# A change to a kernel

A Trainium2 kernel in Tile for eight cores. Each change is traced through the code before it is run; then its result is given, and at the end why.

## The inputs

From the reference program:

~~~python
D_MODEL = 1024
BATCH = 1
SEQ = 512
DEPTH = 2
LRU_WIDTH = D_MODEL
LRU_BLOCKS = 8
LRU_BLOCK = LRU_WIDTH // LRU_BLOCKS
CONV_WIDTH = 4
LRU_C = 8.0
FOX_HEADS = 16
FOX_HEAD_DIM = D_MODEL // FOX_HEADS
FOX_WIDTH = FOX_HEADS * FOX_HEAD_DIM
FOX_BLOCK = 128
MLSTM_HEADS = 8
MLSTM_HEAD_DIM = D_MODEL // MLSTM_HEADS
MLSTM_WIDTH = MLSTM_HEADS * MLSTM_HEAD_DIM
MLSTM_CHUNK = 64
N_BRANCHES = 3
PEER_HEADS = 8
PEER_TOPK = 16
N_KEYS = 128
N_EXPERTS = N_KEYS * N_KEYS
PEER_QDIM = 256
PEER_HALF = PEER_QDIM // 2
PEER_BLOCK = 64
NORM_EPS = 1e-6
IN_SIZES = (LRU_WIDTH, 3 * FOX_WIDTH, FOX_HEADS, 3 * MLSTM_WIDTH, 2 * MLSTM_HEADS, MLSTM_WIDTH, N_BRANCHES * D_MODEL)
IN_COLS = LRU_WIDTH + 3 * FOX_WIDTH + FOX_HEADS + 3 * MLSTM_WIDTH + 2 * MLSTM_HEADS + MLSTM_WIDTH + N_BRANCHES * D_MODEL
kernel_name = 'hybrid_rglru_fox_mlstm_peer'
~~~

The reference program's inputs, by name, type and shape, before any split over the cores:

~~~text
x: bfloat16 [1, 512, 1024]
norm1_w: bfloat16 [2, 1024]
w_in: bfloat16 [2, 1024, 11296]
lru_conv_w: bfloat16 [2, 4, 1024]
lru_conv_b: bfloat16 [2, 1024]
lru_wa: bfloat16 [2, 8, 128, 128]
lru_ba: bfloat16 [2, 1024]
lru_wx: bfloat16 [2, 8, 128, 128]
lru_bx: bfloat16 [2, 1024]
lru_lambda: bfloat16 [2, 1024]
fox_fgate_b: bfloat16 [2, 16]
mlstm_igate_b: bfloat16 [2, 8]
mlstm_fgate_b: bfloat16 [2, 8]
mlstm_norm_w: bfloat16 [2, 1024]
merge_gate_b: bfloat16 [2, 3072]
w_br_lru: bfloat16 [2, 1024, 1024]
w_br_fox: bfloat16 [2, 1024, 1024]
w_br_mlstm: bfloat16 [2, 1024, 1024]
w_out: bfloat16 [2, 1024, 1024]
norm2_w: bfloat16 [2, 1024]
peer_wq: bfloat16 [2, 1024, 2048]
peer_subkeys1: bfloat16 [2, 128, 128]
peer_subkeys2: bfloat16 [2, 128, 128]
peer_u: bfloat16 [2, 16384, 1024]
peer_v: bfloat16 [2, 16384, 1024]
final_norm_w: bfloat16 [1024]
~~~

## The kernel

This version passes the check below. Parts that the changes do not touch are left out, as marked.

~~~python
from contextlib import ExitStack
import concourse.bass as bass
from concourse import mybir
from concourse.kernels.custom_comms.mesh import tile_mesh_allgather_device, tile_mesh_alltoall_device
BF = mybir.dt.bfloat16
F16 = mybir.dt.float16
F32 = mybir.dt.float32
U32 = mybir.dt.uint32
ALU = mybir.AluOpType
AF = mybir.ActivationFunctionType
AX = mybir.AxisListType
G8 = [list(range(8))]
EPS = 1e-6
NEG = -3.0e38
C3 = ("core_a", "core_b", "hbm")
def input_shard_spec():
    return {
        "lru_conv_w": (None, None, C3),
        "lru_conv_b": (None, C3),
        "lru_wa": (None, C3, None, None),
        "lru_ba": (None, C3),
        "lru_wx": (None, C3, None, None),
# ... lines 23 to 31 left out
def kernel(tc, ins, outs):
    nc = tc.nc
    V, A, PE, GP, SP = nc.vector, nc.scalar, nc.tensor, nc.gpsimd, nc.sync
    pid = SP.partition_id()
    pidv = V.partition_id()
    NLE, EXPT, GELU = "natural_log_exp_and_others", "exp_and_others", "gelu_apprx_tanh_and_others"
    HF = [slice(0, 32), slice(32, 64)]
    with (
        tc.sbuf_pool(name="const", bufs=1) as cp,
        tc.sbuf_pool(name="wts", bufs=1) as wp,
        tc.sbuf_pool(name="act", bufs=1) as ap_,
        tc.psum_pool(name="ps", bufs=4) as pp,
        tc.manual_schedule(engines={mybir.EngineType.PE, mybir.EngineType.Activation}),
    ):
        def mm_ps(name, dt=F32):
            return pp.tile([128, 512 if dt == F32 else 1024], dt, name=name, tag="mm")
        def sm_ps(name, dt=F32):
            return pp.tile([128, 512 if dt == F32 else 1024], dt, name=name, tag="sm")
        TWO = ("E1", "P", "PT")
        def tl(name, shape, dt, tag):
            return ap_.tile(list(shape), dt, name=name, tag=tag, bufs=2 if tag in TWO else 1)
        def big(name, shape=(128, 8, 1024), dt=BF):
            return wp.tile(list(shape), dt, name=name, tag="big", bufs=5)
        def after(dma, inst):
            tc.add_manual_dep(dma.ins, inst.ins.name,
                              mybir.DependencyInfo(mybir.DependencyClass.Sync, mybir.DependencyReason.SCHED_ONLY),
                              reason="order")
        def preload(s):
            A.preload_act_table_set(s)
        preload(NLE)
        xin = big("xin", (128, 2, 4, 1024), BF)
        x_sb = xin[:, 0]
        xs = xin[:, 1].bitcast(F16)
        for i in range(4):
            SP.dma_start(out=x_sb[:, i, :], in_=ins["x"][0, i * 128:(i + 1) * 128, :])
        xo = tl("xo", [64, 1024], BF, "Et")
        for h in range(2):
            SP.dma_start(out=xo[HF[h], :], in_=ins["x"][0, bass.ds(256 * h + pid * 32, 32), :])
        rows = cp.tile([128, 128], BF, name="rows")
        V.memset(rows[:], 0.0)
# ... lines 72 to 74 left out
        SEG = dict(lru=0, fq=1024, fk=2048, fv=3072, mq=4112, mk=5136, mv=6160, mo=7200,
                   g0=8224, g1=9248, g2=10272)
        WO = {s: i * 128 for i, s in enumerate(("lru", "fq", "fk", "mq", "mk", "mo", "g0", "g1", "g2", "fv", "mv", "g"))}
        def load_win(l):
            wt = wp.tile([128, 8 * 1568], BF, name=f"win{l}", tag="win")
# ... lines 80 to 85 left out
            wgl = cp.tile([128, 8, 32], BF, name=f"wgl{l}", tag="wgl")
            def ld(s):
                SP.dma_start(out=v[s], in_=wl[:, :, bass.ds(SEG[s] + pid * 128, 128)])
# ... lines 89 to 110 left out
        gbb = cp.tile([128, 2], BF, name="gbb")
# ... lines 112 to 118 left out
        identh = cp.tile([128, 128], F16, name="identh")
        identb = cp.tile([128, 128], BF, name="identb")
        identf = cp.tile([128, 128], F32, name="identf")
# ... lines 122 to 125 left out
        onesb = cp.tile([128, 128], BF, name="onesb")
        V.memset(onesb[:], 1.0)
        maskb = cp.tile([128, 128], F16, name="maskb")
# ... lines 129 to 131 left out
        mask01 = cp.tile([128, 128], F16, name="mask01")
# ... lines 133 to 135 left out
        iota = cp.tile([128, 128], F16, name="iota")
        GP.iota(iota[:], pattern=[[1, 128]], base=0, channel_multiplier=0,
                allow_small_or_imprecise_dtypes=True)
        sel = cp.tile([128, 16, 8, 16], F16, name="sel")
# ... lines 140 to 142 left out
        self_ = cp.tile([128, 3, 128], F32, name="selrows")
# ... lines 144 to 148 left out
        selcol = cp.tile([128, 2], F32, name="selcol")
# ... lines 150 to 153 left out
        one11 = cp.tile([128, 1], F32, name="one11")
        V.memset(one11[:], 1.0)
        epsc = cp.tile([128, 1], F32, name="epsc")
        V.memset(epsc[:], EPS)
        tiny = cp.tile([128, 1], F32, name="tiny")
        V.memset(tiny[:], 1e-37)
        ones256 = onesb[:, 0:1].broadcast_to([128, 256])
        PTV = (0, 2, 3)
        def bass_pair(t, base):
            return [t[:, base:base + 128], t[:, base + 256:base + 384]]
        ssq = cp.tile([128, 12], F32, name="ssq")
# ... lines 165 to 175 left out
        cols = cp.tile([128, 128], F32, name="cols")
# ... lines 177 to 196 left out
        gb = cp.tile([128, 2], F32, name="gb")
        V.tensor_copy(gb[:], gbb[:])
        half = cp.tile([128, 16], F32, name="half")
# ... lines 200 to 206 left out
        lamt = cp.tile([128, 12], F32, name="lamt")
# ... lines 208 to 213 left out
        kk = cp.tile([128, 4], F32, name="kk")
        V.tensor_scalar(kk[:, 0:2], lamt[:, 8:10], 4.0, None, ALU.mult)
        V.tensor_scalar(kk[:, 2:4], lamt[:, 8:10], -4.0, None, ALU.mult)
        tsel = cp.tile([128, 16], F32, name="tsel")
        V.tensor_reduce(tsel[:], sel[:, :, :, 0], axis=AX.X, op=ALU.add)
        tselh = cp.tile([128, 16], F16, name="tselh")
        V.tensor_copy(tselh[:], tsel[:])
        hmask = cp.tile([128, 8], F32, name="hmask")
        V.tensor_reduce(hmask[:], sel[:, :, :, 0].rearrange("p t h -> p h t"), axis=AX.X, op=ALU.add)
        xT = cp.tile([128, 8, 64], F32, name="xT")
        def own_x():
            xop = sm_ps("xop", BF)
            for k in range(8):
                PE.transpose(xop[:, k * 64:(k + 1) * 64], xo[:, k * 128:(k + 1) * 128], identb[0:64, 0:64])
            V.tensor_copy(xT[:].rearrange("p k t -> p (k t)"), xop[:, 0:512])
        class Rms:
            def __init__(self, wcol, out, sl=slice(0, 64)):
                self.wcol, self.out, self.sl, self.n = wcol, out, sl, sl.stop - sl.start
            def pre(self):
                n, sl = self.n, self.sl
                self.sq = tl("sq", [128, 8, 64], BF, "mhh")
                A.activation(self.sq[:, :, 0:n], xT[:, :, sl], AF.Square)
                self.xw = tl("xw", [128, 8, 64], F32, "mh")
                V.tensor_tensor(self.xw[:, :, 0:n], xT[:, :, sl], self.wcol.unsqueeze(2).broadcast_to([128, 8, n]),
                                ALU.mult)
            def mm(self):
                n = self.n
                ps = sm_ps("rms")
                for k in range(8):
                    PE.matmul(ps[:, 0:n], lhsT=onesb[:], rhs=self.sq[:, k, 0:n], start=(k == 0), stop=(k == 7))
                rs = tl("rs", [128, 2, 64], F32, "rs")
                A.activation(rs[:, 0, 0:n], ps[:, 0:n], AF.Ln, bias=epsc[:], scale=1.0 / 1024)
                A.activation(rs[:, 1, 0:n], rs[:, 0, 0:n], AF.Exp, scale=-0.5)
                V.tensor_tensor(self.out, self.xw[:, :, 0:n], rs[:, 1:2, 0:n].broadcast_to([128, 8, n]), ALU.mult)
        UT = wp.tile([128, 16, 8, 128], BF, name="UT")
        def load_u(l, i):
            return SP.dma_start(out=UT[:, i].rearrange("p k e -> p (k e)"),
                                in_=ins["peer_u"][l][i * 128:(i + 1) * 128, :])
        class Ustream:
            def __init__(self):
                self.i = 0
            def go(self, n):
                for _ in range(n):
                    i = self.i
                    if i >= 16:
                        return
                    utp = mm_ps("utp", BF)
                    for k in range(8):
                        PE.transpose(utp[:, k * 128:(k + 1) * 128], UT[:, i, k, :], identb[:])
                    (V.tensor_copy if i % 2 == 0 else A.copy)(UT[:, i].rearrange("p k e -> p (k e)"), utp[:])
                    self.i += 1
        class Mixer:
            def __init__(self, l, w, xnT):
                self.l, self.w, self.xnT = l, w, xnT
                self.first = None
                self.scr = big(f"scr{l}", (128, 4096), F32)
                self.grow = self.scr[:, 0:2048].rearrange("p (j t) -> p j t", j=4)
                self.gz = self.grow[:, 1, :]
                self.lr = self.grow
                self.negc = self.scr[:, 2048:3072].rearrange("p (j t) -> p j t", j=2)
                self.Mb = self.scr[:, 3072:3584]
                self.og = self.scr[:, 3584:4096]
                self.zp = tl("zp", [128, 515], F32, "zp")
                V.memset(self.zp[:, 0:3], 0.0)
                self.lrx = tl("lrx", [128, 512], F32, "lrx")
                self.fqT = tl("fqT", [128, 512], F16, "fqT")
                self.fkT = tl("fkT", [128, 512], F16, "fkT")
                self.mqT = tl("mqT", [128, 512], F16, "mqT")
                self.mkT = tl("mkT", [128, 512], F16, "mkT")
                self.vx = tl("vx", [128, 4, 257], F16, "vx")
                V.memset(self.vx[:, :, 256:257], 1.0)
                self.xc = tl("xc", [128, 512], F32, "xc")
                self.xch = tl("xch", [128, 512], F16, "E1")
                self.yb = tl("yb", [128, 4, 128], F16, "E1")
                self.snd = tl("snd", [128, 8, 6, 64], F16, "A8")
                self.fst = tl("fst", [128, 4, 3, 2], F32, "fst")
                self.ss = tl("ss", [128, 2, 512], F32, "D4")
                self.col = tl("col", [128, 4, 5], F32, "col")
                self.Em = tl("Em", [128, 1280], F16, "C4")
                self.mst = tl("mst", [128, 4, 12], F32, "mst")
                self.mh = None
                self.mr = tl("mr", [128, 8], F32, "mr")
                self.mhh = None
                self.P, self.PT, self.sp, self.op = {}, {}, {}, {}
            def proj(self, seg, h):
                ps = mm_ps("proj")
                for k in range(8):
                    m = PE.matmul(ps[:, 0:256], lhsT=self.w[seg][:, k, :], rhs=self.xnT[:, k, 256 * h:256 * h + 256],
                                  start=(k == 0), stop=(k == 7))
                    if h == 1 and self.first is None:
                        self.first = m
                return ps[:, 0:256]
            def hs(self, h):
                return slice(256 * h, 256 * h + 256)
            def p_lru(self, h):
                A.copy(self.zp[:, 3 + 256 * h:259 + 256 * h], self.proj("lru", h))
            def p_g(self, h):
                A.activation(self.gz[:, self.hs(h)], self.proj("g", h), AF.Identity, bias=gb[:, self.l:self.l + 1])
            def p_fq(self, h):
                A.activation(self.fqT[:, self.hs(h)], self.proj("fq", h), AF.Copy, scale=0.125)
            def p_fk(self, h):
                V.tensor_copy(self.fkT[:, self.hs(h)], self.proj("fk", h))
            def p_mq(self, h):
                A.activation(self.mqT[:, self.hs(h)], self.proj("mq", h), AF.Copy, scale=128.0 ** -0.5)
            def p_mk(self, h):
                V.tensor_copy(self.mkT[:, self.hs(h)], self.proj("mk", h))
            def p_v(self, i):
                vps = mm_ps("vps")
                for k in range(8):
                    PE.matmul(vps[:, 0:256], lhsT=self.xnT[:, k, i * 128:(i + 1) * 128], rhs=self.w["v"][:, k, :],
                              start=(k == 0), stop=(k == 7))
                V.tensor_copy(self.vx[:, i, 0:256], vps[:, 0:256])
            def slot(self, s, h):
                return self.snd[:, :, s, HF[h]]
            def tok(self, apx):
                return apx.rearrange("p (r j) -> p r j", r=8)
            def p_gate(self, b, h):
                A.activation(self.slot(3 + b, h), self.tok(self.proj(f"g{b}", h)), AF.Tanh, bias=hgb(self.l, b), scale=0.5)
            def p_og(self, h):
                og = self.og[:, self.hs(h)]
                A.activation(og, self.proj("mo", h), AF.Tanh, scale=0.5)
                V.tensor_scalar(og, og, 1.0, hnw(self.l), ALU.add, ALU.mult)
            def g_chain(self, h):
                g, hs = self.grow, self.hs(h)
                gz = self.gz[:, hs]
                t = self.og[:, hs]
                A.activation(t, gz, AF.Abs)
                A.activation(t, t, AF.Exp, scale=-1.0)
                A.activation(t, t, AF.Ln, bias=one11[:])
                V.scalar_tensor_tensor(t, gz, 0.0, t, ALU.min, ALU.subtract)
                V.tensor_tensor_scan(g[:, 3, hs], ones256, t, 0.0 if h == 0 else g[:, 3, 255:256], ALU.mult, ALU.add)
            def g_fix(self, h):
                hs = self.hs(h)
                V.tensor_copy(self.grow[96:97, 3, hs], self.gz[96:97, hs])
            def conv(self, h):
                l, zp, hs = self.l, self.zp, self.hs(h)
                xc = self.xc[:, hs]
                o = 256 * h
                V.tensor_scalar(xc, zp[:, 3 + o:259 + o], cw(l, 3), cvec(0, l), ALU.mult, ALU.add)
                for k in range(3):
                    V.scalar_tensor_tensor(xc, zp[:, k + o:k + o + 256], cw(l, k), xc, ALU.mult, ALU.add)
            def lru_gates(self, h):
                hs = self.hs(h)
                A.copy(self.xch[:, hs], self.xc[:, hs])
                rp = self.rp = mm_ps("rp")
                PE.matmul(rp[:, 0:256], lhsT=self.w["wa"], rhs=self.xch[:, hs], start=True, stop=True)
                PE.matmul(rp[:, 256:512], lhsT=self.w["wx"], rhs=self.xch[:, hs], start=True, stop=True)
            def lru_act(self, h):
                l, hs, lr, rp = self.l, self.hs(h), self.lr, self.rp
                t3, l0, l1, l2 = self.lrx[:, hs], lr[:, 0, hs], lr[:, 1, hs], lr[:, 2, hs]
                A.activation(l0, rp[:, 0:256], AF.Tanh, bias=hba(l), scale=0.5)
                A.activation(l1, rp[:, 256:512], AF.Tanh, bias=hbx(l), scale=0.5)
                A.activation(l2, l0, AF.Exp, bias=kk[:, 2 + l:3 + l], scale=kk[:, 2 + l:3 + l])
                A.activation(l0, l0, AF.Tanh, bias=kk[:, l:l + 1], scale=kk[:, l:l + 1])
                V.tensor_tensor(t3, l2, l2, ALU.mult)
                V.scalar_tensor_tensor(t3, t3, 1.0, l0, ALU.add, ALU.mult)
                V.scalar_tensor_tensor(l1, l1, 1.0, self.xc[:, hs], ALU.add, ALU.mult)
            def lru_end(self, h):
                hs, lr, t3 = self.hs(h), self.lr, self.lrx[:, self.hs(h)]
                A.activation(t3, t3, AF.Ln, bias=tiny[:])
                A.activation(t3, t3, AF.Exp, scale=0.5)
                V.scalar_tensor_tensor(lr[:, 1, hs], lr[:, 1, hs], 0.5, t3, ALU.mult, ALU.mult)
                V.tensor_tensor_scan(lr[:, 0, hs], lr[:, 2, hs], lr[:, 1, hs], 0.0 if h == 0 else lr[:, 0, 255:256],
                                     ALU.mult, ALU.add)
            def lru_out(self, h):
                A.copy(self.slot(0, h), self.tok(self.lr[:, 0, self.hs(h)]))
            def m_eps(self, h):
                hs = self.hs(h)
                eps_ = sm_ps("eps_")
                PE.matmul(eps_[:, 0:256], lhsT=self_[:, 2, :], rhs=self.grow[:, 3, hs], start=True, stop=True)
                V.tensor_tensor_scan(self.Mb[:, hs], ones256, eps_[:, 0:256], 0.0 if h == 0 else self.Mb[:, 255:256],
                                     ALU.mult, ALU.max)
            def m_col(self, h):
                colp = sm_ps("colp")
                for jj in range(2):
                    j = 2 * h + jj
                    PE.matmul(colp[:, 4 * jj:4 * jj + 2], lhsT=self.grow[:, 3, j * 128:(j + 1) * 128], rhs=selcol[:],
                              start=True, stop=True)
                    PE.matmul(colp[:, 4 * jj + 2:4 * jj + 3], lhsT=self.Mb[0:1, j * 128:(j + 1) * 128], rhs=one11[0:1, :],
                              start=True, stop=True)
                c = self.col[:, 2 * h:2 * h + 2, :]
                V.tensor_copy(c[:, :, 0:3], colp[:, 0:8].rearrange("p (j x) -> p j x", j=2)[:, :, 0:3])
                V.tensor_tensor(c[:, :, 3], c[:, :, 1], c[:, :, 2], ALU.add)
                A.activation(c[:, :, 4], c[:, :, 3], AF.Exp, scale=-1.0)
            EB = {0: [(0, [(0, 0, 0), (1, 1, 256)], 384)],
                  1: [(384, [(0, 2, 0), (1, 2, 256)], 512), (896, [(2, 2, 0), (3, 3, 256)], 384)]}
            def epos(self, j, i):
                for base, blks, _ in self.EB[i // 2]:
                    for jj, q0, o in blks:
                        if jj == j:
                            return base + o + (i - q0) * 128
            def m_sp(self, h):
                for gi, (base, blks, n) in enumerate(self.EB[h]):
                    sp = self.sp[gi] = sm_ps("sp")
                    for j, q0, o in blks:
                        w = (2 * h + 2 - q0) * 128
                        PE.matmul(sp[:, o:o + w], lhsT=self.mkT[:, j * 128:(j + 1) * 128],
                                  rhs=self.mqT[:, q0 * 128:q0 * 128 + w], start=True, stop=True)
            def m_E(self, h):
                for gi, (base, blks, n) in enumerate(self.EB[h]):
                    Et = tl("Et", [128, 512], F32, "Et")
                    for j, q0, o in blks:
                        w = (2 * h + 2 - q0) * 128
                        A.activation(Et[:, o:o + w], self.Mb[:, q0 * 128:q0 * 128 + w], AF.Exp,
                                     bias=self.col[:, j, 0:1], scale=-1.0)
                    E = self.Em[:, base:base + n]
                    V.scalar_tensor_tensor(E, Et[:, 0:n], 1.0, self.sp[gi][:, 0:n], ALU.min, ALU.mult)
                    if h == 0 or gi == 1:
                        d = bass_pair(self.Em, base)
                        for x in d:
                            V.tensor_tensor(x, x, mask01[:], ALU.mult)
            def m_nps(self, h):
                if self.mh is None:
                    self.mh = tl("mh", [128, 4, 128], F32, "mh")
                mst, mh = self.mst, self.mh
                nps = sm_ps("nps")
                for ii in range(2):
                    i = 2 * h + ii
                    for j in range(i + 1):
                        e = self.epos(j, i)
                        PE.matmul(nps[:, 129 * ii:129 * ii + 129], lhsT=self.Em[:, e:e + 128], rhs=self.vx[:, j, 128:257],
                                  start=(j == 0), stop=(j == i))
                n3 = nps[:, 0:258].rearrange("p (i c) -> p i c", i=2)
                m2 = mst[:, 2 * h:2 * h + 2, :]
                V.scalar_tensor_tensor(m2[:, :, 1], n3[:, :, 128], -1.0, self.col[:, 2 * h:2 * h + 2, 4], ALU.mult, ALU.max)
                V.tensor_tensor(m2[:, :, 0], n3[:, :, 128], m2[:, :, 1], ALU.max)
                V.reciprocal(m2[:, :, 1], m2[:, :, 0])
                V.tensor_tensor(mh[:, 2 * h:2 * h + 2, :], n3[:, :, 0:128], m2[:, :, 1:2].broadcast_to([128, 2, 128]), ALU.mult)
                for i in (2 * h, 2 * h + 1):
                    V.bn_stats(mst[:, i, 2:8], mh[:, i, :])
                    V.bn_aggr(mst[:, i, 8:10], mst[:, i, 2:8])
            def m_ln(self, h):
                mst, mh, mr = self.mst, self.mh, self.mr
                A.activation(mr[:, 2 * h:2 * h + 2], mst[:, 2 * h:2 * h + 2, 9], AF.Ln, bias=epsc[:])
                A.activation(mr[:, 4 + 2 * h:6 + 2 * h], mr[:, 2 * h:2 * h + 2], AF.Exp, scale=-0.5)
                if self.mhh is None:
                    self.mhh = tl("mhh", [128, 4, 128], F16, "mhh")
                for i in (2 * h, 2 * h + 1):
                    V.tensor_scalar(self.mhh[:, i, :], mh[:, i, :], mst[:, i, 8:9], mr[:, 4 + i:5 + i],
                                    ALU.subtract, ALU.mult)
            def m_out(self, h):
                mtp = sm_ps("mtp", F16)
                for i in range(2):
                    PE.transpose(mtp[:, i * 128:(i + 1) * 128], self.mhh[:, 2 * h + i, :], identh[:])
                V.tensor_tensor(self.slot(2, h), self.tok(mtp[:, 0:256]), self.tok(self.og[:, self.hs(h)]), ALU.mult)
            def f_negc(self, h):
                hs = self.hs(h)
                ncp = sm_ps("ncp")
                for x in range(2):
                    PE.matmul(ncp[:, 256 * x:256 * x + 256], lhsT=self_[:, x, :], rhs=self.grow[:, 3, hs], start=True, stop=True)
                A.copy(self.negc[:, :, hs], ncp[:].rearrange("p (x t) -> p x t", x=2))
            def f_S(self, qt):
                n = (qt + 1) * 128
                fst = self.fst[:, qt]
                for x in range(2):
                    S = mm_ps("S")
                    hp = slice(64 * x, 64 * x + 64)
                    PE.matmul(S[:, 0:n], lhsT=self.fqT[hp, qt * 128:n], rhs=self.fkT[hp, 0:n], start=True, stop=False)
                    PE.matmul(S[:, n - 128:n], lhsT=identh[:], rhs=maskb[:], start=False, stop=True)
                    V.tensor_tensor_reduce(self.ss[:, x, 0:n], S[:, 0:n], self.negc[:, x, 0:n], 1.0, NEG, ALU.add, ALU.max,
                                           fst[:, 0, x:x + 1])
                V.tensor_scalar(fst[:, 1, :], fst[:, 0, :], -1.0, None, ALU.mult)
            def f_E(self, qt):
                n = (qt + 1) * 128
                fst = self.fst[:, qt]
                P = self.P[qt] = tl("P", [128, 2, 512], F16, "P")
                for x in range(2):
                    A.activation(P[:, x, 0:n], self.ss[:, x, 0:n], AF.Exp, bias=fst[:, 1, x:x + 1],
                                 accum_out=fst[:, 2, x:x + 1])
                V.reciprocal(fst[:, 0, :], fst[:, 2, :])
            def f_T(self, qt):
                n = (qt + 1) * 128
                ptp = sm_ps("ptp", F16)
                for x in range(2):
                    for j in range(qt + 1):
                        PE.transpose(ptp[:, x * n + j * 128:x * n + (j + 1) * 128], self.P[qt][:, x, j * 128:(j + 1) * 128],
                                     identh[:])
                PT = self.PT[qt] = tl("PT", [128, 1024], F16, "PT")
                (V.tensor_copy if qt in PTV else A.copy)(PT[:, 0:2 * n], ptp[:, 0:2 * n])
            def f_O(self, qt):
                n = (qt + 1) * 128
                op = sm_ps("op")
                for x in range(2):
                    for j in range(qt + 1):
                        PE.matmul(op[:, 64 * x:64 * x + 64], lhsT=self.PT[qt][:, x * n + j * 128:x * n + (j + 1) * 128],
                                  rhs=self.vx[:, j, 64 * x:64 * x + 64], start=(j == 0), stop=(j == qt))
                V.tensor_tensor(self.yb[:, qt, :].rearrange("p (x d) -> p x d", x=2),
                                op[:, 0:128].rearrange("p (x d) -> p x d", x=2),
                                self.fst[:, qt, 0, :].unsqueeze(2).broadcast_to([128, 2, 64]), ALU.mult)
            def f_Y(self, qt):
                ytp = sm_ps("ytp", F16)
                PE.transpose(ytp[:, 0:128], self.yb[:, qt, :], identh[:])
                r0 = 4 * (qt % 2)
                V.tensor_copy(self.snd[:, r0:r0 + 4, 1, HF[qt // 2]], ytp[:, 0:128].rearrange("p (r j) -> p r j", r=4))
            def half(self, h, us, hook1=None, hook2=None):
                q0, q1 = 2 * h, 2 * h + 1
                self.p_g(h)
                self.p_lru(h)
                self.p_fq(h)
                self.g_chain(h)
                self.conv(h)
                self.p_fk(h)
                self.g_fix(h)
                self.p_v(2 * h)
                self.p_v(2 * h + 1)
                self.m_eps(h)
                self.f_negc(h)
                self.p_mq(h)
                if hook1:
                    hook1()
                self.p_mk(h)
                self.lru_gates(h)
                self.f_S(q0)
                self.m_col(h)
                if hook2:
                    hook2()
                preload(EXPT)
                self.f_E(q0)
                self.lru_act(h)
                self.m_sp(h)
                self.f_S(q1)
                self.p_og(h)
                self.f_T(q0)
                self.m_E(h)
                self.p_gate(0, h)
                self.f_E(q1)
                self.f_O(q0)
                self.p_gate(1, h)
                self.f_T(q1)
                self.m_nps(h)
                self.p_gate(2, h)
                self.f_Y(q0)
                preload(NLE)
                self.lru_end(h)
                self.f_O(q1)
                us.go(1)
                self.m_ln(h)
                self.f_Y(q1)
                us.go(1)
                self.m_out(h)
                self.lru_out(h)
        class Vphase:
            def __init__(self, l, act, wrc, vt):
                self.l, self.act, self.wrc, self.vt = l, act, wrc, vt
            def coef(self, hh):
                for i4 in range(4):
                    s4 = slice(4 * i4, 4 * i4 + 4)
                    wv_ = self.wrc[hh][:, :, s4, :].rearrange("p r i t -> p i r t")
                    V.tensor_tensor(wv_, self.act[:].rearrange("p i (r t) -> p i r t", r=8)[:, s4, :, HF[hh]],
                                    wv_, ALU.mult)
                self.ysn = tl("ysn", [128, 8, 8, 32], F16, "D4")
            def k(self, hh, k):
                vp = mm_ps("vp")
                for i in range(16):
                    PE.matmul(vp[:, 0:256], lhsT=self.vt[i // 8][:, i % 8, k * 128:(k + 1) * 128],
                              rhs=self.wrc[hh][:, :, i, :], start=(i == 0), stop=(i == 15))
                (V.tensor_copy if k % 2 == 0 else A.copy)(
                    self.ysn[:, :, k, :], vp[:, 0:256].rearrange("p (r t) -> p r t", r=8))
            def send(self):
                self.yrc = tl("yrc", [128, 8, 8, 32], F16, "C4")
                tile_mesh_alltoall_device(tc, self.yrc[:].rearrange("p r k t -> p r (k t)"),
                                          self.ysn[:].rearrange("p r k t -> p r (k t)"), replica_groups=G8)
            def red(self, hh):
                yp = sm_ps("yp")
                for r in range(8):
                    PE.matmul(yp[:, 0:256], lhsT=identh[:], rhs=self.yrc[:, r].rearrange("p k t -> p (k t)"),
                              start=(r == 0), stop=(r == 7))
                V.tensor_tensor(xT[:, :, HF[hh]], xT[:, :, HF[hh]],
                                yp[:, 0:256].rearrange("p (k t) -> p k t", k=8), ALU.add)
        def final_half(hh, rms, fT):
            ob = tl("ob", [32, 1024], BF, "Et")
            for j in range(2):
                fp = sm_ps("fp")
                for k in range(4):
                    PE.transpose(fp[0:32, k * 128:(k + 1) * 128], fT[:, 4 * j + k, :], identf[:])
                (V.tensor_copy if j == 0 else A.copy)(ob[:, j * 512:(j + 1) * 512], fp[0:32, :])
            og_ = big(f"og{hh}", (32, 8, 1024))
            tile_mesh_allgather_device(tc, og_[:], ob[:], "R p f -> S p R f", replica_groups=G8)
            SP.dma_start(out=outs[0][0, 256 * hh:256 * hh + 256, :].rearrange("(r t) d -> t r d", r=8), in_=og_[:])
        own_x()
        def load_merge(l, dep):
            wbr = []
            for nme in ("w_br_lru", "w_br_fox", "w_br_mlstm", "w_out"):
                t = big(f"{nme}_{l}")
                for q in range(4):
                    d = SP.dma_start(out=t[:, 2 * q:2 * q + 2, :],
                                     in_=ins[nme][l].rearrange("(k p) c -> p k c", p=128)[:, 2 * q:2 * q + 2, :])
                    if dep is not None:
                        after(d, dep)
                wbr.append(t)
            return wbr[:3], wbr[3]
        class Nofill:
            @staticmethod
            def go(n):
                pass
        mix = Mixer(0, w_cur, xnT)
        us_next = Ustream()
        for l in range(2):
            w = w_cur
            us = us_next
            if l == 0:
                wbr, wo = load_merge(0, None)
                mix.half(0, Nofill)
                mix.half(1, Nofill)
            else:
                mix.half(1, us)
                wbr, wo = load_merge(1, mix.first)
            rcvb = big(f"rcv{l}", (128, 4096), F32)
            rcv = rcvb[:, 0:1536].bitcast(F16).rearrange("p (r s t) -> p r s t", r=8, s=6)
            tile_mesh_alltoall_device(tc, rcv.rearrange("p r s t -> p r (s t)"),
                                      mix.snd[:].rearrange("p r s t -> p r (s t)"), replica_groups=G8)
            subn = tl("subn", [128, 2, 128], BF, "subn")
            SP.dma_start(out=subn[:, 0, :], in_=ins["peer_subkeys1"][l])
            SP.dma_start(out=subn[:, 1, :], in_=ins["peer_subkeys2"][l])
            subT = tl("subT", [128, 2, 128], BF, "subT")
            sbp = sm_ps("sbp", BF)
            for j in range(2):
                PE.transpose(sbp[:, j * 128:(j + 1) * 128], subn[:, j, :], identb[:])
            V.tensor_copy(subT[:].rearrange("p j n -> p (j n)"), sbp[:, 0:256])
            wq = [wp.tile([128, 8, 1024], BF, name=f"wq0_{l}", tag="win"), big(f"wq1_{l}")]
            for hf in range(2):
                for q in range(4):
                    SP.dma_start(out=wq[hf][:, 2 * q:2 * q + 2, :],
                                 in_=ins["peer_wq"][l].rearrange("(k p) c -> p k c", p=128)[
                                     :, 2 * q:2 * q + 2, hf * 1024:(hf + 1) * 1024])
            if l == 0:
                for i in range(3):
                    load_u(0, i)
            us.go(0 if l == 0 else 8)
            mT = tl("mT", [128, 8, 64], F16, "mT")
            macc = rcvb[:, 1536:3072].rearrange("p (b j t) -> p b j t", b=3, j=8)
            for b in range(3):
                mp = mm_ps("mp")
                for j in range(8):
                    for k in range(8):
                        PE.matmul(mp[:, j * 64:(j + 1) * 64], lhsT=wbr[b][:, k, j * 128:(j + 1) * 128],
                                  rhs=rcv[:, k, b, :], start=(k == 0), stop=(k == 7))
                V.scalar_tensor_tensor(macc[:, b], rcv[:, :, 3 + b, :], 1.0, mp[:].rearrange("p (j t) -> p j t", j=8),
                                       ALU.add, ALU.mult)
                if b == 1:
                    V.tensor_tensor(macc[:, 0], macc[:, 0], macc[:, 1], ALU.add)
            V.tensor_tensor(mT[:], macc[:, 0], macc[:, 2], ALU.add)
            us.go(0 if l == 0 else 2)
            xp = mm_ps("xp")
            for j in range(8):
                for k in range(8):
                    PE.matmul(xp[:, j * 64:(j + 1) * 64], lhsT=wo[:, k, j * 128:(j + 1) * 128], rhs=mT[:, k, :],
                              start=(k == 0), stop=(k == 7))
            V.scalar_tensor_tensor(xT[:].rearrange("p k t -> p (k t)"), xp[:], 0.5,
                                   xT[:].rearrange("p k t -> p (k t)"), ALU.mult, ALU.add)
            hown = tl("hown", [128, 8, 64], F16, "hown")
            r2 = Rms(n2(l), hown[:])
            r2.pre()
            us.go(1 if l == 0 else 2)
            r2.mm()
            us.go(0 if l == 0 else 16)
            hnT = tl(f"hnT{l}", [128, 8, 512], F16, "xnT")
            tile_mesh_allgather_device(tc, hnT[:].rearrange("p k (r t) -> p k r t", r=8), hown[:],
                                       "R p k t -> S p k R t", replica_groups=G8)
            qT = tl("qT", [128, 2, 4, 16, 8], F16, "zp")
            qps = [sm_ps("qp"), sm_ps("qp")]
            for hw in range(2):
                for hf in range(2):
                    for h in range(4 * hw, 4 * hw + 4):
                        c = (h % 4) * 256 + hf * 128
                        for k in range(8):
                            PE.matmul(qps[hf][:, h * 64:(h + 1) * 64], lhsT=wq[hw][:, k, c:c + 128],
                                      rhs=hown[:, k, :], start=(k == 0), stop=(k == 7))
            sps = [sm_ps("s1p"), sm_ps("s2p")]
            for hf in range(2):
                (V.tensor_copy if hf == 0 else A.copy)(
                    qT[:, hf], qps[hf][:].rearrange("p (h t T) -> p T t h", h=8, T=4))
            for hf in range(2):
                for T in range(4):
                    PE.matmul(sps[hf][:, T * 128:(T + 1) * 128], lhsT=qT[:, hf, T].rearrange("p t h -> p (t h)"),
                              rhs=subT[:, hf, :], start=True, stop=True)
            vsrc = ins["peer_v"][l].rearrange("(i p) d -> p i d", p=128)
            act = big(f"act{l}", (128, 16, 512), F16)
            wrb = big(f"wr{l}", (128, 2, 8, 16, 32), F16)
# ... lines 693 to 717 left out
            for T in range(4):
# ... lines 719 to 721 left out
                V.max(ct[:, T, 8:16], cr[:])
            b16 = lambda a: a.broadcast_to([128, 4, 16])
            sm = tl("sm", [128, 8, 4, 16], F32, "mh")
            z = tl("z", [128, 8, 4], F32, "z")
# ... lines 726 to 730 left out
            V.tensor_tensor(z[:, 2, :], z[:, 2, :], sm[:, 0, :, 15], ALU.subtract)
            V.tensor_tensor(z[:, 4, :], ct[:, :, 15], v2[:, :, 0], ALU.subtract)
            V.scalar_tensor_tensor(z[:, 5, :], z[:, 2, :], -(2.0 ** -19), z[:, 4, :], ALU.mult, ALU.add)
            V.tensor_tensor(sm[:, 5], b16(z[:, 5, :].unsqueeze(2)), v1[:], ALU.subtract)
            V.tensor_scalar(sm[:, 5], sm[:, 5], 1.0, None, ALU.min)
            sc = tl("sc", [128, 4, 128], F32, "Et")
            V.tensor_tensor(sc[:], sps[1][:].rearrange("p (T n) -> p T n", T=4),
                            v2[:, :, 0:1].broadcast_to([128, 4, 128]), ALU.subtract)
            def u_tile(i):
                if l == 0 and us.i <= i + 1:
                    us.go(i + 2 - us.i)
                up = mm_ps("up")
                for k in range(8):
                    m = PE.matmul(up[:], lhsT=UT[:, i, k, :], rhs=hnT[:, k, :], start=(k == 0), stop=(k == 7))
                if i == 0:
                    if l == 0:
                        for ii in range(3, 16):
                            after(load_u(0, ii), m)
                    for j in range(2):
                        for q in range(4):
                            after(SP.dma_start(out=vt[j][:, 2 * q:2 * q + 2, :],
                                               in_=vsrc[:, 8 * j + 2 * q:8 * j + 2 * q + 2, :]), m)
                A.activation(act[:, i, :], up[:], AF.Gelu_apprx_tanh)
            preload(GELU)
            ui = 0
            while ui < 6:
                u_tile(ui)
                ui += 1
            preload(NLE)
            ehl = tl("ehl", [128, 2, 4, 128], F16, "xc")
            A.activation(sm[:, 1], sm[:, 0], AF.Exp)
# ... lines 762 to 764 left out
            A.activation(ehl[:, 0], sc[:], AF.Copy, scale=4096.0)
            preload(GELU)
            V.tensor_reduce(z[:, 0, :], sm[:, 1], axis=AX.X, op=ALU.add)
            V.reciprocal(z[:, 1, :], z[:, 0, :])
# ... lines 769 to 771 left out
            V.scalar_tensor_tensor(ehl[:, 1], sc[:], 4096.0, ehl[:, 0], ALU.mult, ALU.subtract)
            zz = tl("zz", [128, 4096], mybir.dt.uint8, "C4")
            zq = zz[:, 0:2048].bitcast(F32).rearrange("p (T n) -> p T n", T=4)
            zh = zz[:, 2048:4096].bitcast(F16).rearrange("p (j T n) -> p j T n", j=2, T=4)
# ... lines 776 to 807 left out
            def w_mm(t, pa):
                hh, tt = t // 8, t % 8
                if tt == 0:
                    wsn[hh] = tl(f"wsn{hh}", [128, 8, 16, 8, 4], F16, "A8")
                wps = sm_ps("wps")
                for T in range(4):
                    PE.matmul(wps[:, T * 128:(T + 1) * 128], lhsT=pa[0][:, T, :], rhs=pa[1][:, T, :], start=True, stop=True)
                A.copy(wsn[hh][:, :, :, tt, :].rearrange("p c i T -> p (c i) T"),
                       wps[:].rearrange("p (T ci) -> p ci T", T=4))
                if tt == 7:
                    tile_mesh_alltoall_device(tc, wrc[hh].rearrange("p r i t -> p r (i t)"),
                                              wsn[hh][:].rearrange("p c i t T -> p c (i t T)"), replica_groups=G8)
# ... lines 820 to 863 left out
            if l == 0:
                xnT = tl("xnT1", [128, 8, 512], F16, "xnT")
                def ag(h):
                    tile_mesh_allgather_device(
                        tc, xnT[:, :, 256 * h:256 * h + 256].rearrange("p k (r t) -> p k r t", r=8), xown[:, :, HF[h]],
                        "R p k t -> S p k R t", replica_groups=G8)
                ag(0)
            else:
                vph.k(1, 4)
                final_half(0, rr[0], fTs[0])
            for k in range(4 if l == 0 else 5, 8):
                vph.k(1, k)
            vph.send()
            if l == 0:
                us_next = Ustream()
                mix = Mixer(1, w_cur, xnT)
                def redb():
                    vph.red(1)
                    rr[1].pre()
                def rmsb():
                    rr[1].mm()
                    ag(1)
                mix.half(0, us_next, redb, rmsb)
            else:
                vph.red(1)
                rr[1].pre()
                rr[1].mm()
                final_half(1, rr[1], fTs[1])
~~~

## The check

Each version is built for the chip and then run in the instruction-level simulator with its race detector on. The run must end, and the outputs must be finite and agree with the reference within bounds. A version can fail by a data race, a semaphore race, a deadlock, NaN or inf, wrong values, a read of memory that it has not written, or a refusal by the build. The simulator fills memory that was never written with NaN and refuses most reads of bytes that still belong to an earlier tile. Tile gives a tile its slot at its first write; tiles of one tag take their slots in the order in which the code first writes them, while other ready work may be reordered; a deadlock over slots is found when the kernel is built.

## Change 1, to the kernel above

~~~diff
--- before.py
+++ after.py
@@ -41,7 +41,7 @@
         tc.sbuf_pool(name="wts", bufs=1) as wp,
         tc.sbuf_pool(name="act", bufs=1) as ap_,
         tc.psum_pool(name="ps", bufs=4) as pp,
-        tc.manual_schedule(engines={mybir.EngineType.PE, mybir.EngineType.Activation}),
+        tc.manual_schedule(engines={mybir.EngineType.PE, mybir.EngineType.Activation, mybir.EngineType.SP}),
     ):
         def mm_ps(name, dt=F32):
             return pp.tile([128, 512 if dt == F32 else 1024], dt, name=name, tag="mm")
@@ -505,53 +505,99 @@
                 PE.transpose(ytp[:, 0:128], self.yb[:, qt, :], identh[:])
                 r0 = 4 * (qt % 2)
                 V.tensor_copy(self.snd[:, r0:r0 + 4, 1, HF[qt // 2]], ytp[:, 0:128].rearrange("p (r j) -> p r j", r=4))
-            def half(self, h, us, hook1=None, hook2=None):
-                q0, q1 = 2 * h, 2 * h + 1
-                self.p_g(h)
-                self.p_lru(h)
-                self.p_fq(h)
-                self.g_chain(h)
-                self.conv(h)
-                self.p_fk(h)
-                self.g_fix(h)
-                self.p_v(2 * h)
-                self.p_v(2 * h + 1)
-                self.m_eps(h)
-                self.f_negc(h)
-                self.p_mq(h)
-                if hook1:
-                    hook1()
-                self.p_mk(h)
-                self.lru_gates(h)
-                self.f_S(q0)
-                self.m_col(h)
-                if hook2:
-                    hook2()
+            def part1(self, hook1, hook2):
+                early = self.l == 0
+                self.p_g(0)
+                self.p_lru(0)
+                hook1()
+                if early:
+                    self.p_g(1)
+                self.p_fq(0)
+                self.g_chain(0)
+                self.conv(0)
+                self.p_fk(0)
+                hook2()
+                if early:
+                    self.g_chain(1)
+                self.g_fix(0)
+                self.p_v(0)
+                self.p_v(1)
+                self.m_eps(0)
+                self.f_negc(0)
+                self.p_mq(0)
+                self.p_mk(0)
+                self.lru_gates(0)
+                self.f_S(0)
+                self.m_col(0)
+                self.f_S(1)
+                self.m_sp(0)
                 preload(EXPT)
-                self.f_E(q0)
-                self.lru_act(h)
-                self.m_sp(h)
-                self.f_S(q1)
-                self.p_og(h)
-                self.f_T(q0)
-                self.m_E(h)
-                self.p_gate(0, h)
-                self.f_E(q1)
-                self.f_O(q0)
-                self.p_gate(1, h)
-                self.f_T(q1)
-                self.m_nps(h)
-                self.p_gate(2, h)
-                self.f_Y(q0)
+                self.f_E(0)
+                self.lru_act(0)
+                self.p_og(0)
+                self.f_E(1)
+                self.m_E(0)
+                self.f_T(0)
+                self.p_gate(0, 0)
+            def part2(self, us):
+                early = self.l == 0
+                if not early:
+                    self.p_g(1)
+                self.p_lru(1)
+                self.f_T(1)
+                self.f_O(0)
+                self.p_gate(1, 0)
+                self.m_nps(0)
+                self.p_gate(2, 0)
                 preload(NLE)
-                self.lru_end(h)
-                self.f_O(q1)
+                if not early:
+                    self.g_chain(1)
+                self.f_Y(0)
+                self.f_O(1)
+                self.conv(1)
+                self.p_fq(1)
+                self.g_fix(1)
+                self.lru_end(0)
+                self.f_Y(1)
+                self.p_fk(1)
+                self.m_ln(0)
+                self.p_v(2)
+                self.p_v(3)
+                self.m_eps(1)
+                self.f_negc(1)
+                self.p_mq(1)
+                self.m_out(0)
+                self.lru_out(0)
+                self.p_mk(1)
+                self.lru_gates(1)
+                self.f_S(2)
+                self.m_col(1)
+                self.f_S(3)
+                self.m_sp(1)
+                preload(EXPT)
+                self.f_E(2)
+                self.lru_act(1)
+                self.p_og(1)
+                self.f_E(3)
+                self.m_E(1)
+                self.f_T(2)
+                self.p_gate(0, 1)
+                self.f_T(3)
+                self.f_O(2)
+                self.p_gate(1, 1)
+                self.m_nps(1)
+                self.p_gate(2, 1)
+                preload(NLE)
+                self.lru_end(1)
+                self.f_Y(2)
+                self.f_O(3)
                 us.go(1)
-                self.m_ln(h)
-                self.f_Y(q1)
+                self.m_ln(1)
+                self.f_Y(3)
                 us.go(1)
-                self.m_out(h)
-                self.lru_out(h)
+                self.lru_out(1)
+                us.go(1)
+                self.m_out(1)
         class Vphase:
             def __init__(self, l, act, wrc, vt):
                 self.l, self.act, self.wrc, self.vt = l, act, wrc, vt
@@ -602,10 +648,6 @@
                         after(d, dep)
                 wbr.append(t)
             return wbr[:3], wbr[3]
-        class Nofill:
-            @staticmethod
-            def go(n):
-                pass
         mix = Mixer(0, w_cur, xnT)
         us_next = Ustream()
         for l in range(2):
@@ -613,10 +655,12 @@
             us = us_next
             if l == 0:
                 wbr, wo = load_merge(0, None)
-                mix.half(0, Nofill)
-                mix.half(1, Nofill)
+                for i in range(16):
+                    load_u(0, i)
+                mix.part1(lambda: None, lambda: None)
+                mix.part2(us)
             else:
-                mix.half(1, us)
+                mix.part2(us)
                 wbr, wo = load_merge(1, mix.first)
             rcvb = big(f"rcv{l}", (128, 4096), F32)
             rcv = rcvb[:, 0:1536].bitcast(F16).rearrange("p (r s t) -> p r s t", r=8, s=6)
@@ -631,29 +675,27 @@
                 PE.transpose(sbp[:, j * 128:(j + 1) * 128], subn[:, j, :], identb[:])
             V.tensor_copy(subT[:].rearrange("p j n -> p (j n)"), sbp[:, 0:256])
             wq = [wp.tile([128, 8, 1024], BF, name=f"wq0_{l}", tag="win"), big(f"wq1_{l}")]
-            for hf in range(2):
-                for q in range(4):
-                    SP.dma_start(out=wq[hf][:, 2 * q:2 * q + 2, :],
-                                 in_=ins["peer_wq"][l].rearrange("(k p) c -> p k c", p=128)[
-                                     :, 2 * q:2 * q + 2, hf * 1024:(hf + 1) * 1024])
-            if l == 0:
-                for i in range(3):
-                    load_u(0, i)
-            us.go(0 if l == 0 else 8)
+            us.go(8)
             mT = tl("mT", [128, 8, 64], F16, "mT")
             macc = rcvb[:, 1536:3072].rearrange("p (b j t) -> p b j t", b=3, j=8)
             for b in range(3):
                 mp = mm_ps("mp")
                 for j in range(8):
                     for k in range(8):
-                        PE.matmul(mp[:, j * 64:(j + 1) * 64], lhsT=wbr[b][:, k, j * 128:(j + 1) * 128],
-                                  rhs=rcv[:, k, b, :], start=(k == 0), stop=(k == 7))
+                        m = PE.matmul(mp[:, j * 64:(j + 1) * 64], lhsT=wbr[b][:, k, j * 128:(j + 1) * 128],
+                                      rhs=rcv[:, k, b, :], start=(k == 0), stop=(k == 7))
+                        if b == 0 and j == 0 and k == 0:
+                            for hf in range(2):
+                                for q in range(4):
+                                    after(SP.dma_start(out=wq[hf][:, 2 * q:2 * q + 2, :],
+                                                       in_=ins["peer_wq"][l].rearrange("(k p) c -> p k c", p=128)[
+                                                           :, 2 * q:2 * q + 2, hf * 1024:(hf + 1) * 1024]), m)
                 V.scalar_tensor_tensor(macc[:, b], rcv[:, :, 3 + b, :], 1.0, mp[:].rearrange("p (j t) -> p j t", j=8),
                                        ALU.add, ALU.mult)
                 if b == 1:
                     V.tensor_tensor(macc[:, 0], macc[:, 0], macc[:, 1], ALU.add)
             V.tensor_tensor(mT[:], macc[:, 0], macc[:, 2], ALU.add)
-            us.go(0 if l == 0 else 2)
+            us.go(2)
             xp = mm_ps("xp")
             for j in range(8):
                 for k in range(8):
@@ -664,9 +706,9 @@
             hown = tl("hown", [128, 8, 64], F16, "hown")
             r2 = Rms(n2(l), hown[:])
             r2.pre()
-            us.go(1 if l == 0 else 2)
+            us.go(1)
             r2.mm()
-            us.go(0 if l == 0 else 16)
+            us.go(16)
             hnT = tl(f"hnT{l}", [128, 8, 512], F16, "xnT")
             tile_mesh_allgather_device(tc, hnT[:].rearrange("p k (r t) -> p k r t", r=8), hown[:],
                                        "R p k t -> S p k R t", replica_groups=G8)
@@ -737,15 +779,10 @@
             V.tensor_tensor(sc[:], sps[1][:].rearrange("p (T n) -> p T n", T=4),
                             v2[:, :, 0:1].broadcast_to([128, 4, 128]), ALU.subtract)
             def u_tile(i):
-                if l == 0 and us.i <= i + 1:
-                    us.go(i + 2 - us.i)
                 up = mm_ps("up")
                 for k in range(8):
                     m = PE.matmul(up[:], lhsT=UT[:, i, k, :], rhs=hnT[:, k, :], start=(k == 0), stop=(k == 7))
                 if i == 0:
-                    if l == 0:
-                        for ii in range(3, 16):
-                            after(load_u(0, ii), m)
                     for j in range(2):
                         for q in range(4):
                             after(SP.dma_start(out=vt[j][:, 2 * q:2 * q + 2, :],
@@ -883,7 +920,7 @@
                 def rmsb():
                     rr[1].mm()
                     ag(1)
-                mix.half(0, us_next, redb, rmsb)
+                mix.part1(redb, rmsb)
             else:
                 vph.red(1)
                 rr[1].pre()
~~~

### Trace

1. The hunks, in order.
   - `manual_schedule` also takes SP, so SP instructions keep code order.
   - `half` becomes `part1`/`part2`. Touched: `grow`, `og`, `zp`, `xc`, `ss`, `fst`, `Em`, tags P, PT, E1, Et, and PSUM tags `mm` and `sm` (4 banks each).
   - `Nofill` goes.
   - Layer 0 issues all 16 `load_u(0, i)` before `part1`, and `part2(us)` runs.
   - The `wq` loads move behind the first merge matmul through `after(..., m)`.
   - The `us.go` counts no longer depend on `l`.
   - `u_tile` loses its transposes and loads.
   - The layer 1 mixer starts with `part1(redb, rmsb)`.

2. SP order, layer 0: can the queue block PE? `load_merge(0, None)` fills four "big" slots beside `xin`, five of five, with no wait. The 16 `load_u` writes go to `UT`, which has its own tile. `scr0` is written first by `p_g(0)` and takes the slot of `xin`, whose readers all come earlier. `rcv0` then takes the slot of `scr0`.

3. The `wq` loads wait for matmul `m` at b=0, j=0, k=0. `wq0_0` needs "win", free after the projections. `wq1_0` needs a "big" slot while four merge tiles and `rcv0` are live. `wbr[0]` is freed after the 64 matmuls of b=0, and none of those waits for an SP load queued behind `wq`, so the queue moves on. In layer 1, `load_merge(1, mix.first)` waits for the first h=1 projection. There `early` is false, so that is `p_g(1)` in `part2`, which exists before the call. The slots of `vt` and the calls of `load_win` are in left-out lines; nothing printed forms a cycle.

4. `us` counts in layer 0: `part2` does 3, then 8, 2, 1, 16, and `go` returns at `i >= 16`. So all 16 tiles are transposed before `u_tile(0)`. The removed in-loop transposes and loads leave no reader of an untransposed tile. `i` 0 to 15 each have a `load_u` earlier in code, which Tile orders before the transpose.

5. PSUM: `rp` (mm) is held from `lru_gates(0)` to `lru_act(0)`. Between them `f_S(0)` and `f_S(1)` take four `mm` banks, making five tiles for four slots. Each `S` is freed by its `tensor_tensor_reduce` on VectorE, which waits for nothing later on PE or ScalarE, so the fifth gets its bank. `m_sp(1)` holds two `sm` banks until `m_E(1)`; `f_T(2)` comes after them in code. No stall.

6. Tags with two buffers: P[0], P[1] are written in `part1`; P[2] at `f_E(2)` follows `f_T(0)`, and P[3] follows `f_T(1)`. PT[2] follows `f_O(0)`, and PT[3] follows `f_O(1)`. The order holds.

7. `g_chain(1)` now runs before `g_fix(0)` in layer 0. Its seed is `g[:, 3, 255:256]`. On partition 96 that seed is the unfixed scan, but `g_fix(1)` overwrites partition 96 of row 3 for columns 256:512 afterwards. The other partitions are untouched by `g_fix(0)`. Its scratch `og[:, 256:512]` is rewritten by `p_og(1)` later, and `p_og(0)` writes the other half. `lru_act(0)` overwrites `lr[:, 1, 0:256]`, which shares `gz`, only after `g_fix(0)`; `gz[:, 256:512]` survives until `g_fix(1)`. Harmless.

8. Layer 1: `hook2` writes the second half of `xnT` through `ag(1)` inside `part1`. All h=1 projections, and `p_v(2)`, `p_v(3)`, stand in `part2`, so the RAW edge exists. The `early` test is what keeps `p_g(1)` out of `part1` there.

9. Does any buffer carry one query tile at a time? `self.ss = tl("ss", [128, 2, 512], F32, "D4")` is made once per Mixer and has no `qt` index. `f_S` writes `self.ss[:, x, 0:n]` with `n = (qt + 1) * 128`; `f_E` reads `self.ss[:, x, 0:n]` from column 0 as well. Before the change the order was `f_S(q0)`, `f_E(q0)`, `f_S(q1)`, `f_E(q1)`.

10. The new order by hand, in `part1`.
    - `f_S(0)`: writes `ss[:, x, 0:128]`, the logits of queries 0..127, mask included; maximum into `fst[:, 0, 0, x]`.
    - `f_S(1)`: n=256, writes `ss[:, x, 0:256]`, the logits of queries 128..255.
    - `f_E(0)`: reads `ss[:, x, 0:128]`, now rows of queries 128..255 against keys 0..127, with the bias of query tile 0.

    Tile follows code order, so the read gets an edge on the second write. It is neither a race nor an unwritten read; the data are simply those of qt=1. In `part2`, `f_S(2)` (n=384), `f_S(3)` (n=512) and then `f_E(2)` repeat the fault.

11. What comes out? `fst` has a `qt` index, so `f_E(0)` uses the maximum of tile 0 and the logits of tile 1. The mask matmul of `f_S(1)` covers only columns 128:256, so keys 0..127 are unmasked for tile 0: query 0 attends to key 127. `accum_out` sums the same wrong exponentials, so the rows still normalise. `f_E(1)` is right. Half of the attention output, query tiles 0 and 2 of both layers, is wrong in every head, on every schedule.

12. Finite or not? `P` is F16, and exp(s1 - max0) overflows above about 11. Row 0 has max0 from key 0 alone, while unmasked keys carry `negc` of up to 127 accumulated forget terms. With forget gates near 1 the excess is a few units and stays finite; with gates near one half it reaches tens, and inf would become NaN in the transposes. The gate bias comes from inputs in left-out lines, so this is not settled.

13. Weighing: SP order, slots, PSUM, `grow` and `us` close in steps 2 to 8. The certain fault is `ss`, overwritten by `f_S(1)` and `f_S(3)` before `f_E(0)` and `f_E(2)` read it. No build refusal or race is expected from it. The forecast is finite, wrong values, with NaN from F16 overflow as the nearest alternative.

Verdict before the run: it gives wrong values (chance of passing: 3 in 100).

### Result

The version produced NaN or inf.

~~~text
concourse.bass_interp.WorkerFailure: Worker process crashed during simulation: 1 (exit code 1), 2 (exit code 1), 3 (exit code 1), 4 (exit code 1), 5 (exit code 1), 6 (exit code 1), 7 (exit code 1), 8 (exit code 1)
Worker 1 raised bass_rust.NonfiniteError: ptp_543 has 1358 nonfinite elements, 4.144287109375%
(The other workers' errors are in this exception's `raised`, and on stderr.)
~~~

## Trying a fix

Steps 10 to 12 found this fault. Worker 1's 1358 nonfinite elements are 4.144287109375% of 32768, 128 rows by 256 columns: the `ptp` read of `f_T(0)`. Each `f_E` must read `ss` before the next `f_S`; reordering both pairs needs no unproven SBUF space.

~~~diff
--- before.py
+++ after.py
@@ -530,8 +530,8 @@
                 self.f_S(0)
                 self.m_col(0)
-                self.f_S(1)
                 self.m_sp(0)
                 preload(EXPT)
                 self.f_E(0)
+                self.f_S(1)
                 self.lru_act(0)
                 self.p_og(0)
@@ -573,8 +573,8 @@
                 self.f_S(2)
                 self.m_col(1)
-                self.f_S(3)
                 self.m_sp(1)
                 preload(EXPT)
                 self.f_E(2)
+                self.f_S(3)
                 self.lru_act(1)
                 self.p_og(1)
~~~

Both `f_E(0)` and `f_E(2)` now read their own logits and maxima, so no exponent is above zero and the F16 tiles stay finite. No tile or byte is added. The later reductions wait only for an `f_E` already ahead in ScalarE's order, so the `mm` banks drain. What remains is a second fault hidden by the NaN, such as one in left-out lines under the new SP order; the printed halves show none. Chance of passing: 88 in 100.

The patched version passed the check.

The pass confirms that the patch cures the fault in the simulator; on a chip it was not run. Neither hunk was tested alone. The patch gives up issuing `f_S(1)` and `f_S(3)` ahead of `f_E(0)` and `f_E(2)`; the printed code shows no further place to mend. The forecast's "wait only for an `f_E`" is false: each `V.tensor_tensor_reduce` also waits for the matmuls into `S` and the copy into `negc`.

## Why change 1 failed

The deciding rule comes from the code: a shared scratch tile gives its last writer's data. The original kernel was protected by `self.f_E(q0)` standing before `self.f_S(q1)`.

Step 12 left open whether the values stay finite. `P` is F16; past 65504, that is exponents above about 11.1, it becomes inf. `f_E(0)` uses the negated maxima of queries 0..127, which cover only keys the causal mask allows, while the mask matmul of `f_S(1)` falls on columns 128:256. So nothing bounds the exponents of columns 0:128.

On a chip the same ordered instructions read the same wrong logits, so the harm is real; not run there.

The trace in hindsight. Steps 9 to 11 reached the cause. The ranking in step 13 went wrong: "finite, wrong values, with NaN from F16 overflow as the nearest alternative". Step 12 named the overflow limit, then left it as "not settled", and step 13 chose finite anyway. An excess of 11.1 over up to 127 unmasked keys needs only about 0.09 per key, assuming `negc` rises by key as the left-out selector rows suggest.

Step 11's "the rows still normalise" is false once an element of `P` is inf: the Trainium skill's page on ScalarE activation tables states that the accumulator adds the fp32 results, so `accum_out` into the F32 `fst` can stay finite while the F16 `P` holds inf, and the two no longer match. Step 12's claim that inf "would become NaN in the transposes" was not established; inf alone meets the message. The trace named no second fault, and the pass of the patched version shows none.

To carry over. When reordering software-pipelined stages, check each scratch tile without a stage index for a second write before the last read of the first write's data. If the stale pairing breaks a softmax's maximum subtraction, test the exponent against the F16 limit before forecasting finite values.
